# A change to a kernel

A Trainium2 kernel in Tile. Each change is traced through the code before it is run; then its result is given, and at the end why.

## The inputs

From the reference program:

~~~python
D_MODEL = 1024
BATCH = 1
SEQ = 512
DEPTH = 2
HEAD_DIM = 64
EPS = 1e-6
NEG_INF = -1e30
A_HEADS = 8
A_BRANCHES = ((128, 1), (512, 4), (2048, 16))
T5_BUCKETS = 32
T5_MAX_DIST = 1024
B_HEADS = 8
B_Q_RANK = 768
B_KV_RANK = 256
B_NOPE = 64
B_ROPE = 32
B_V = 64
ROPE_BASE = 10000.0
ATTN_BLOCK = 128
C_GROUPS = 8
C_GROUP_W = 64
C_CHUNK = 128
C_WIDTH = C_GROUPS * C_GROUP_W
D_HEADS = 8
GRID_W = 64
NA_ROWS = 8
NA_COLS = 16
FFN_HIDDEN = -(-8 * D_MODEL // (3 * 256)) * 256
A_WIDTH = A_HEADS * HEAD_DIM
D_WIDTH = D_HEADS * HEAD_DIM
EVEN_IN = 3 * A_WIDTH + B_Q_RANK + B_KV_RANK + B_ROPE
EVEN_MIX = A_WIDTH + B_HEADS * B_V
ODD_IN = 2 * C_WIDTH + 3 * D_WIDTH
ODD_MIX = C_WIDTH + D_WIDTH
N_EVEN = (DEPTH + 1) // 2
N_ODD = DEPTH // 2
DEPTH_2 = 1
HEAD_SIZE = 64
D_RWKV = D_MODEL
N_HEADS_RWKV = D_RWKV // HEAD_SIZE
DECAY_RANK = 64
AAA_RANK = 64
GATE_RANK = 128
VRES_RANK = 32
D_CONV = D_MODEL
CONV_WIDTH = 31
D_FF = 4 * D_MODEL
RMS_EPS = 1e-6
LN_EPS = 1e-5
DEPTH_3 = 1
def setup_inputs(seed=0):
    out = dict(first_inputs(seed))
    for name, value in second_inputs(seed + 1).items():
        if name != "x":
            out[name + "_2"] = value
    for name, value in third_inputs(seed + 2).items():
        if name != "x":
            out[name + "_3"] = value
    return out
def setup_inputs(seed=0):
    import zlib
    import numpy as np
    out = dict(_drawn_inputs(seed))
    spreads = {}
    factors = {'w_decay_up_2': 5.265,
     'k_k_2': 2.712,
     'gn_gain_2': 4.637,
     'gn_bias_2': 8.0,
     'conv_b_2': 8.0,
     'conv_ln_gain_2': 4.426,
     'conv_ln_bias_2': 8.0,
     'rel_bias_3': 6.65,
     'norm_mix_g_3': 3.576,
     'm_conv_w_3': 3.237,
     'm_conv_b_3': 200.0,
     'm_norm_g_3': 27.861,
     'da_lambda_3': 8.0,
     'da_norm_g_3': 25.915,
     'norm_ffn_g_3': 4.461,
     'ffn_conv_b_3': 4.79,
     'norm_ple_g_3': 200.0,
     'w_ple_gate_3': 28.744,
     'norm_final_g_3': 24.369,
     'p_3': 8.0,
     'w_ple_3': 8.0}
    for name, (base, spread) in spreads.items():
        noise = np.random.default_rng([zlib.crc32(name.encode()), seed]).standard_normal(out[name].shape)
        drawn = base * np.exp(spread * noise) if base else spread * noise
        out[name] = __import__('jax').numpy.asarray(drawn.astype(out[name].dtype))
    for name, factor in factors.items():
        out[name] = (out[name] * factor).astype(out[name].dtype)
    return out
~~~

## The kernel

This version passes the check below. Parts that the changes do not touch are left out, as marked.

~~~python
import math
from contextlib import ExitStack
import numpy as np
import concourse.bass as bass
import concourse.tile as tile
from concourse import mybir
F32 = mybir.dt.float32
F32R = mybir.dt.float32r
I32 = mybir.dt.int32
AF = mybir.ActivationFunctionType
ALU = mybir.AluOpType
AX = mybir.AxisListType
PSUM = bass.MemoryType.PSUM
T = 512
# ... lines 15 to 19 left out
class Prog:
    def __init__(self, tc, ctx, a, dbg=None):
# ... lines 22 to 30 left out
        self.lo_on = "v"
# ... lines 32 to 51 left out
    def tmp(self, name, parts=128):
        return self.sp.tile([parts, T], F32, tag="tmp", name=name, bufs=3)
# ... lines 54 to 56 left out
        if self.dbg is not None and name in self.dbg:
            ap_or_fn(self.dbg[name])
    def params(self, group, items):
# ... lines 60 to 63 left out
        stages = [self.tmp(f"parst_{group}{i}")[:, 0:128] for i in range(nt)]
# ... lines 65 to 84 left out
    def wsplit(self, n, width, loads, perm=None):
# ... lines 86 to 88 left out
        with self.tc.high_priority():
            raw = self.wp.tile([128, n, width], F32, tag="raw", name="raw")
            for dst, src in loads:
                nc.sync.dma_start(out=dst(raw), in_=src)
            for k in range(0, n, m):
                r = raw[:, k:min(n, k + m), :]
                hi = self.wp.tile([128, min(m, n - k), width], F32R, tag="whi", name="whi", bufs=4)
                lo = self.wp.tile([128, min(m, n - k), width], F32R, tag="wlo", name="wlo", bufs=4)
                parts.append((hi, lo))
                eng = nc.gpsimd if self.lo_on[self.n_slab % len(self.lo_on)] == "p" else nc.vector
# ... lines 99 to 103 left out
    def mm3(self, ps, whi, wlo, xhi, xlo, start, stop):
        nc = self.nc
        first = self.mm(ps, lhsT=whi, rhs=xhi, start=start, stop=False)
        self.mm(ps, lhsT=whi, rhs=xlo, start=False, stop=False)
        self.mm(ps, lhsT=wlo, rhs=xhi, start=False, stop=stop)
        return first
    def mm(self, *a, **k):
        i = self.nc.tensor.matmul(*a, **k)
        if self.rec is not None:
            self.rec.append(i)
        return i
    def tp(self, *a, **k):
        i = self.nc.tensor.transpose(*a, **k)
        if self.rec is not None:
            self.rec.append(i)
        return i
    def seg(self, *name):
        self.rec = None if name == (None,) else self.segs.setdefault(name, [])
    def issue_after(self, ins, earlier):
        self.tc.add_manual_dep(ins.ins, earlier.ins.name,
                               mybir.DependencyInfo(mybir.DependencyClass.NoSync, mybir.DependencyReason.DATA),
                               reason="issue order")
    def queue_after_sum(self, ins, k):
        if self.norm_ins is not None and k == self.norm_k:
            self.issue_after(ins, self.norm_ins)
            self.norm_ins = None
    def slab(self, W, k0, n, ranges, perm=None):
        width = sum(w for _, w in ranges)
        loads, off = [], 0
        for c0, w in ranges:
            loads.append((lambda t, off=off, w=w: t[:, :, off:off + w],
# ... lines 135 to 175 left out
    def split(self, t, c, pool=None, tag="h", gain=None):
        nc = self.nc
        hi, lo = self.hbuf(c, pool, tag)
        if gain is None:
            nc.scalar.copy(hi, t)
            nc.vector.tensor_tensor(out=lo, in0=t, in1=fr(hi), op=ALU.subtract)
        else:
            nc.scalar.activation(out=hi, in_=t, func=AF.Copy, scale=gain)
            self.split_ins = nc.vector.scalar_tensor_tensor(out=lo, in0=t, scalar=gain, in1=fr(hi), op0=ALU.mult, op1=ALU.subtract)
        return hi, lo
    def sqadd(self, ss, t, c, scale=1.0):
        nc = self.nc
        if c == 0:
            nc.scalar.activation(out=ss, in_=t, func=AF.Square, scale=scale)
        else:
            sq = self.sq("sq")
            nc.scalar.activation(out=sq, in_=t, func=AF.Square, scale=scale)
            (nc.gpsimd if c < 4 else nc.vector).tensor_tensor(out=ss, in0=ss, in1=sq, op=ALU.add)
    def sumsq(self, tiles, scale=None, before=None, ends=1):
# ... lines 195 to 200 left out
        for c, t in enumerate(tiles):
            sc = scale(c) if scale else 1.0
            if c < n - ends:
                self.sqadd(ss, t, c, scale=sc)
            else:
                self.nc.scalar.activation(out=last, in_=t, func=AF.Square, scale=sc)
        return [ss, last][:1 + ends]
    def colsum(self, sss, after=None):
# ... lines 209 to 211 left out
        for i, ss in enumerate(sss):
            for b in range(NB):
                first = i == 0 and b == 0
                self.sum_ins = self.mm(ps[:, 0:8] if first else ps[:, b * 2:b * 2 + 2],
                                                lhsT=ss[:, b * 128:(b + 1) * 128],
                                                rhs=self.one_z if first else self.ones[:, 0:2],
                                                start=first, stop=i == len(sss) - 1 and b == NB - 1)
                if after is not None:
                    self.issue_after(self.sum_ins, after)
# ... lines 221 to 260 left out
    def norm_in(self, gain):
        act = {}
        def before(c):
            act[c] = self.split(self.x[c], c, gain=self.col(gain[0], gain[1] + c))
# ... lines 265 to 286 left out
def fm_groups(c0, n, per=4, last=()):
    out, m = [], 0
    sizes = [per] * ((n - sum(last)) // per) + list(last)
    for k in sizes:
        out.append(([(c0 + m * 128, k * 128)], [(m + i, i * 128, 128) for i in range(k)]))
        m += k
    return out
class Block1:
    def attn_pools(self, st):
        tc = self.tc
        self.ap = st.enter_context(tc.tile_pool(name="attn", bufs=1))
        self.app = st.enter_context(tc.tile_pool(name="attnp", bufs=2))
    def attend(self, scores, bias, vt, po):
        nc = self.nc
        for q0 in (0, 2):
            PTs = []
            for e in range(2):
                PT = self.app.tile([128, NB, T // 2], F32, tag="PT", name="PT", bufs=4)
                PTs.append(PT)
                for qb in (q0, q0 + 1):
# ... lines 307 to 311 left out
                    if bias is not None:
                        nc.vector.tensor_tensor_reduce(out=p, in0=ps, in1=bias(e, qb), scale=1.0, scalar=3.0e38,
                                                       op0=ALU.add, op1=ALU.min, accum_out=mn)
                        nc.scalar.activation(out=p, in_=p, func=AF.Exp, scale=-1.0, bias=mn, accum_out=den)
                    else:
                        nc.vector.tensor_reduce(out=mn, in_=ps, axis=AX.X, op=ALU.min)
                        nc.scalar.activation(out=p, in_=ps, func=AF.Exp, scale=-1.0, bias=mn, accum_out=den)
# ... lines 319 to 321 left out
                    else:
                        nc.scalar.activation(out=p, in_=p, func=AF.Copy, scale=den)
# ... lines 324 to 335 left out
    def evac_v(self, v, y):
        nc = self.nc
        def f(b, ps, c0=0):
            nc.scalar.activation(out=v[:, b, c0:c0 + ps.shape[-1]], in_=ps, func=AF.Copy, scale=y[:, b:b + 1])
        return f
    def toeplitz_table(self, tab, onehot, add, nh, name):
# ... lines 342 to 346 left out
        for c in range(0, n, T):
            w = min(T, n - c)
            oh, ad, o = self.tmp("oh")[0:32, 0:w], self.tmp("ad")[0:nh, 0:w], self.tmp("o")[0:nh, 0:w]
# ... lines 350 to 368 left out
    def layer0(self):
        nc, a, tc = self.nc, self.a, self.tc
        with ExitStack() as st:
# ... lines 372 to 374 left out
            W = a["ev_w_in"][0]
# ... lines 376 to 381 left out
            kt = [ap.tile([128, T], F32, name=f"k{h}") for h in range(4)]
# ... lines 383 to 390 left out
            def ev_k(m, ps):
                nc.vector.tensor_tensor(out=kt[m], in0=ps, in1=R, op=ALU.mult)
# ... lines 393 to 399 left out
            def ev_c(m, ps):
                if m == 8:
                    t = self.tmp("kpe")
# ... lines 403 to 405 left out
                t = self.tmp("cq")
                nc.vector.tensor_tensor(out=t, in0=ps, in1=R, op=ALU.mult)
                if m < 6:
                    cq[m] = self.split(t, m, ap, "c", self.col("ev_q_gain", m))
                    self.sqadd(ssq, t, m)
                else:
                    cq[m] = self.split(t, m, ap, "c", self.col("ev_kv_gain", m - 6))
                    self.sqadd(sskv, t, m - 6)
            gr = fm_groups(1536, 8)
            gr.append(([(2560, 32)], [(8, 0, 32)]))
# ... lines 416 to 423 left out
            for m in range(4):
                Th = [self.toeplitz(tabA, 2 * m + e, 127, 896, "toep") for e in range(2)]
                def sc(e, qb, ps):
                    self.mm(ps, lhsT=qz[2 * m + e][:, qb * 128:(qb + 1) * 128], rhs=kt[m], start=True, stop=True)
# ... lines 428 to 430 left out
                mix[m] = self.split(po, m)
            self.dump("a_out", lambda d: [nc.sync.dma_start(out=d[i], in_=fr(mix[i][0])) for i in range(4)])
            qh, kh = {}, {}
            def ev_uq(tid, ps):
# ... lines 435 to 441 left out
                sh = self.tmp("rsh")
                nc.scalar.copy(sh, ps)
                t = self.tmp("rt")
                nc.vector.tensor_tensor(out=t, in0=ps, in1=CR, op=ALU.mult)
                sw = self.tmp("rsw")
# ... lines 447 to 484 left out
            for m in range(4):
# ... lines 486 to 489 left out
                mix[4 + m] = self.split(po, 4 + m)
            self.dump("b_out", lambda d: [nc.sync.dma_start(out=d[i], in_=fr(mix[4 + i][0])) for i in range(4)])
            self.gemm_fm(a["ev_w_out"][0], 4, [mix[4 + i] for i in range(4)], fm_groups(0, 8, last=LAST), self.resid)
    def rope(self, t, C, S):
        nc = self.nc
        sw = self.tmp("kswap")[64:96, :]
# ... lines 496 to 501 left out
    def ffn_swiglu(self, layer, extra=None):
# ... lines 503 to 505 left out
        with self.tc.tile_pool(name="ffn", bufs=1) as fp:
            if extra is not None:
                extra = extra(fp)
            for c0, n in ((0, 12), (12, 10)):
                hid = {}
                part = {}
                def ev(tid, ps):
# ... lines 513 to 515 left out
                    if kind == "g":
                        nc.scalar.activation(out=t, in_=t, func=AF.Silu)
                        part[c] = t
                        if extra is not None and c % 4 == 0:
                            next(extra)
                    else:
                        nc.gpsimd.tensor_tensor(out=t, in0=t, in1=part[c], op=ALU.mult)
                        hid[c] = self.split(t, c, fp, "hid")
                groups = []
                for c in range(0, n, 2):
                    f = (c0 + c) * 128
                    groups.append(([(f, 256), (2816 + f, 256)],
# ... lines 528 to 530 left out
    def layer1(self):
# ... lines 532 to 542 left out
        with ExitStack() as st:
# ... lines 544 to 546 left out
            W = a["od_w_in"][0]
# ... lines 548 to 563 left out
            def ev_vs(b, ps):
                nc.scalar.activation(out=v[:, b, :], in_=ps, func=AF.Gelu_apprx_tanh, scale=y[:, b:b + 1])
# ... lines 566 to 588 left out
            kt = [ap.tile([128, T], F32, name=f"k{h}") for h in range(4)]
# ... lines 590 to 594 left out
            Rn = self.tmp("Rn")
# ... lines 596 to 600 left out
            def ev_k(m, ps):
                nc.vector.tensor_tensor(out=kt[m], in0=ps, in1=R, op=ALU.mult)
            def ev_u(m, ps):
                t = self.tmp("nu")
# ... lines 605 to 610 left out
            for m in range(4):
# ... lines 612 to 617 left out
                t = self.tmp("sg")
# ... lines 619 to 623 left out
                mix[m] = self.split(t, m)
# ... lines 625 to 628 left out
            for h in range(8):
# ... lines 630 to 634 left out
                B = app.tile([128, 3, 8, 32], F32, tag="B", name="B", bufs=2)
                for t in range(3):
                    nc.gpsimd.tensor_tensor(out=B[:, t], in0=U[:, :, 16 - 8 * t:48 - 8 * t],
                                            in1=mask[:, t, :].rearrange("p (a m) -> p a m", m=32), op=ALU.add)
                PTs[h % 2] = []
                for cb, s0 in enumerate((0, 8, 24, 32)):
                    ps = self.ps("s", "ps_s")
                    self.mm(ps[:, 0:256], lhsT=qz[h][:, cb * 128:(cb + 1) * 128],
                                     rhs=kt[h // 2].rearrange("p (a c) -> p a c", c=64)[:, :, s0:s0 + 32], start=True, stop=True)
# ... lines 644 to 646 left out
                    nc.vector.tensor_tensor_reduce(out=p, in0=ps[:, 0:256], in1=B[:, (cb + 1) // 2 if cb < 3 else 2].rearrange("p a m -> p (a m)"),
                                                   scale=1.0, scalar=3.0e38, op0=ALU.add, op1=ALU.min, accum_out=mn)
                    nc.scalar.activation(out=p, in_=p, func=AF.Exp, scale=-1.0, bias=mn, accum_out=den)
# ... lines 650 to 652 left out
                    else:
                        nc.scalar.activation(out=p, in_=p, func=AF.Copy, scale=den)
# ... lines 655 to 658 left out
                    PTs[h % 2].append(PT)
# ... lines 660 to 678 left out
class Block2:
    def ada(self, pool):
# ... lines 681 to 684 left out
        for g in range(6):
# ... lines 686 to 694 left out
            for m0 in range(0, 8, 4):
# ... lines 696 to 698 left out
                nc.vector.tensor_reduce(out=self.mod[:, g * 8 + m0:g * 8 + m0 + 4],
                                        in_=ps.rearrange("p (m c) -> p m c", m=4), axis=AX.X, op=ALU.add)
            gs = slice(g * 8, g * 8 + 8)
            nc.vector.tensor_tensor(out=self.mod[:, gs], in0=self.mod[:, gs], in1=self.col("ada_b_2", g * 8, 8), op=ALU.add)
            yield
    def modulated(self, R, A, sh):
        nc = self.nc
        act = []
        for c in range(8):
            t = self.tmp("h")
# ... lines 709 to 713 left out
            act.append((hi, lo))
        return act
    def double_norm(self, gain, eps1, eps2):
        nc = self.nc
        g2 = self.sp.tile([128, 8], F32, tag="gq", name="g2", bufs=1)
        g = self.col(gain, 0, 8)
        nc.vector.tensor_tensor(out=g2, in0=g, in1=g, op=ALU.mult)
# ... lines 721 to 724 left out
        nc.vector.tensor_copy(e[:, 11:12], g2[:, 7:8])
# ... lines 726 to 728 left out
        with self.tc.high_priority():
            for c in range(8):
                sq = s1 if c == 0 else self.tmp("sqn")
                nc.scalar.activation(out=sq, in_=self.x[c], func=AF.Square)
                if c == 0:
                    nc.vector.tensor_scalar(out=s2, in0=s1, scalar1=g2[:, 0:1], scalar2=None, op0=ALU.mult)
                elif c < 7:
                    nc.vector.tensor_tensor(out=s1, in0=s1, in1=sq, op=ALU.add)
                    nc.vector.scalar_tensor_tensor(out=s2, in0=sq, scalar=g2[:, c:c + 1], in1=s2, op0=ALU.mult, op1=ALU.add)
            for t, r in ((s1, e[:, 1:3]), (s2, e[:, 0:2]), (sq, e[:, 10:12])):
                for b in range(NB):
                    first = t is s1 and b == 0
                    self.mm(ps[:, 0:8] if first else ps[:, b * 2:b * 2 + 2], lhsT=t[:, b * 128:(b + 1) * 128],
                                     rhs=e[:, 1:9] if first else r, start=first, stop=t is sq and b == NB - 1)
# ... lines 743 to 748 left out
        def y1(after):
            w = self.sp.tile([128, NB], F32, tag="rs_v", name="rs_v1")
            self.issue_after(nc.vector.tensor_copy(w, v[:, :, 0]), after)
# ... lines 752 to 760 left out
    def block2(self, act, y1):
        nc, a, tc = self.nc, self.a, self.tc
        W = a["w_in_2"][0]
# ... lines 764 to 767 left out
        with ExitStack() as st:
# ... lines 769 to 776 left out
            rp = rst.enter_context(tc.tile_pool(name="rwkv", bufs=1))
# ... lines 778 to 784 left out
            def ev_low(m, ps):
                xs = self.shift(ps, 24 + m, self.tmp("xs_low"))
                if m == 0:
                    tw = rp.tile([128, T], F32, tag="tw", name="tw")
                    alo = rp.tile([128, T], F32, tag="alo", name="alo")
# ... lines 790 to 806 left out
            self.zC = rp.tile([128, 2, 8, 32], F32, name="zC")
            self.zT = rp.tile([128, 8, 64], F32, name="zT")
# ... lines 809 to 830 left out
                    t = rp.tile([128, 2, T], F32R, tag=("ar", "KB", "VU")[c - 2], name="ya", bufs=2)
# ... lines 832 to 841 left out
                return rp.tile([128, T], F32, tag=("zC", "zT")[i], name="yl") if i < 2 else self.rot("yl")
            def y_load(c):
# ... lines 844 to 849 left out
                else:
                    gt, tag = self.tmp("gt"), None
                nc.sync.dma_start(out=gt, in_=g_d[c])
                yt = low["y7"]
                if c < 7:
                    yt = rp.tile([128, T], F32, tag=tag, name="yl") if tag else self.tmp("yt")
                    nc.sync.dma_start(out=yt, in_=y_d[c])
                return gt, yt
            def y_gate(c0, n):
                glo = low["glo"]
                yl = low["yl"]
                if c0 == 7:
                    yl.append(y_load(7))
                w_of = self.slab(a["w_gate_up_2"][0], 0, 1, [(c0 * 128, n * 128)])
                for c in range(c0, c0 + n):
# ... lines 865 to 867 left out
                    gt, yt = yl[c]
                    nc.vector.scalar_tensor_tensor(out=gt, in0=yt, scalar=self.col("gn_bias_2", c), in1=gt,
# ... lines 870 to 880 left out
                        self.x[c] = rp.tile([128, T], F32, tag=("tw", "alo", "E", "kE")[c - 4], name="xt")
                    nc.sync.dma_start(out=self.x[c], in_=x_d[c])
            def split_z():
                for c in range(8):
                    actm[8 + c] = self.split(z[c], c)
            def filler(f):
                with tc.high_priority(offset=self.fill_offset):
# ... lines 888 to 891 left out
                    elif f[0] == "m":
                        for c in range(int(f[1]), int(f[1]) + int(f[2])):
                            gt = self.tmp("gz")
# ... lines 895 to 897 left out
                        self.gate_tiles(W, act, 8 + int(f[1]), int(f[2]), g_d)
                    elif f[0] == "z":
                        self.gate_tiles(W, act, 8 + int(f[1]), int(f[2]), None, z)
                    elif f[0] == "y" and len(f) == 3:
                        y_gate(int(f[1]), int(f[2]))
                    else:
# ... lines 904 to 922 stand in the diff
                for q in {6: (6, 5, 5, 6, 6), 7: (7, 7, 7)}.get(p, (p, p - 1)):
                    if q >= 0:
                        low["y7"] = next(steps[q])
                if p < 7:
# ... lines 927 to 933 stand in the diff
                    self.rwkv_invert(P)
                if p < 6:
                    end = self.in_turn(p, end)
# ... lines 937 to 958 stand in the diff
            while k < 24 and t >= step * k:
                out += self.segs.get(("C", p, k), [])
                k += 1
            out.append(i)
            t += w
        while k < 24:
            out += self.segs.get(("C", p, k), [])
            k += 1
        for a, b in zip(([end] if end is not None else []) + out, out if end is not None else out[1:]):
            self.issue_after(b, a)
        return out[-1]
    def shift(self, ps, mcol, out):
# ... lines 971 to 973 left out
        nc.scalar.activation(out=pp[:, 1:T + 1], in_=ps, func=AF.Copy, scale=self.col("mu_shift_2", mcol))
# ... lines 975 to 978 left out
        return self.rp.tile([128, T], F32, tag="rot", name=name, bufs=6)
# ... lines 980 to 982 left out
    def rwkv_prep(self, W, act, p, low):
        nc, a, tc, rp = self.nc, self.a, self.tc, self.rp
# ... lines 985 to 995 left out
        self.seg("w", p)
# ... lines 997 to 1007 left out
        for b in range(NB):
            self.mm(ps[:, b * 128:(b + 1) * 128], lhsT=sT[:, b * 128:(b + 1) * 128], rhs=self.tri,
                             start=True, stop=True)
        E = rp.tile([128, 8, 65], F32, tag="E", name="E")
        nc.gpsimd.memset(E[:, :, 0:1], 1.0)
# ... lines 1013 to 1019 stand in the diff
            got[tid] = self.shift(ps, {"r": 0, "k": 8, "v": 16}[tid] + p, self.rot("xs_" + tid))
        self.gemm_fm(W, 0, act, [([(p * 128, 128), (1024 + p * 128, 128), (2048 + p * 128, 128)],
                                  [("k", 128, 128), ("r", 0, 128), ("v", 256, 128)])], ev)
        r, k, v = got["r"], got["k"], got["v"]
        yield
        self.seg("kn", p)
        kk = self.rot("kk")
        nc.scalar.activation(out=kk, in_=k, func=AF.Copy, scale=self.col("k_k_2", p))
        sq = self.rp.tile([128, T], F32, tag="ct", name="kksq", bufs=2)
        nc.scalar.activation(out=sq, in_=k, func=AF.Square, scale=self.col("k_k_2", p))
# ... lines 1030 to 1037 left out
        t = self.rp.tile([128, T], F32, tag="ct", name="ka", bufs=2)
        nc.scalar.activation(out=t, in_=at, func=AF.Identity, scale=self.col("k_a_2", p), bias=self.nka[:, p:p + 1])
        nc.vector.scalar_tensor_tensor(out=k, in0=t, scalar=1.0, in1=k, op0=ALU.add, op1=ALU.mult)
        nc.scalar.copy(c8(sq), y8.unsqueeze(2).to_broadcast([128, 8, 64]))
        self.seg("kt", p)
        ps = self.psp("ps_kt")
# ... lines 1044 to 1049 stand in the diff
                                       op0=ALU.mult, op1=ALU.mult)
        nc.vector.tensor_tensor(out=ar[:, :, 0::3, :], in0=c42(c8(r)), in1=c42(E[:, :, 1:65]), op=ALU.mult)
        nc.gpsimd.tensor_tensor(out=kk, in0=kk, in1=at, op=ALU.mult)
        kE = rp.tile([128, 8, 128], F32, tag="kE", name="kE")
        nc.vector.tensor_tensor(out=kE[:, :, 0:64], in0=c8(k), in1=c8(Ei), op=ALU.mult)
        nc.vector.tensor_tensor(out=kE[:, :, 64:128], in0=c8(kk), in1=c8(Ei), op=ALU.mult)
        MLR = rp.tile([128, 2, 4, 4, 64], F32, tag="MLR", name="MLR", bufs=2)
        arc, MLRc = ar.rearrange("p b (c s) t -> p (b c) (s t)", c=2), MLR.rearrange("p e b (c s) t -> p e (b c) (s t)", c=2)
        self.seg("M", p)
# ... lines 1059 to 1073 left out
        nc.gpsimd.tensor_tensor(out=kE, in0=kE, in1=GC.unsqueeze(2).to_broadcast([128, 8, 128]), op=ALU.mult)
        KB = rp.tile([128, 8, 128], F32, tag="KB", name="KB", bufs=2)
# ... lines 1076 to 1080 left out
        VUz = rp.tile([128, 8 * 128 + 64], F32, tag="VU", name="VU", bufs=2)
        VU = VUz[:, 0:1024].rearrange("p (c m) -> p c m", m=128)
# ... lines 1083 to 1094 left out
        yield dict(p=p, Ld=Ld, ar=arc, KB=KB, VU=VU, MLR=MLR, MLRc=MLRc, GC=GC, bon=bon)
    def cdma(self, **kw):
        self.nc.scalar.dma_start(**kw)
    def rwkv_invert(self, P):
        nc, tc, rp, p = self.nc, self.tc, self.rp, P["p"]
        L = rp.tile([128, 32, 32], F32, tag="uL", name="uL")
        X = rp.tile([128, 8, 32], F32, tag="uX", name="uX")
        nc.gpsimd.memset(X, 0.0)
# ... lines 1103 to 1105 left out
        for h in range(4):
            nc.gpsimd.memset(X.rearrange("p a b -> p (a b)")[h * 32:h * 32 + 32, h:256:36], 1.0)
        nc.gpsimd.memset(L.rearrange("p a b -> p (a b)")[:, 0:1024:33], 1.0)
        tm = rp.tile([128, 576], F32, tag="uT", name="uT")
        M = rp.tile([128, 4, 8, 8], F32, tag="uM", name="uM")
        Lf, Mf = L.rearrange("p s t -> p (s t)"), M.rearrange("p g s t -> p (g s t)")
        def prod(out, x, y, dims):
            n = int(np.prod(dims))
            tv = tm[:, 0:n].rearrange({2: "p (a b) -> p a b", 3: "p (a b c) -> p a b c"}[len(dims)],
                                      **dict(zip("bc", dims[1:])))
            nc.vector.tensor_tensor(out=tv, in0=x, in1=y, op=ALU.mult)
# ... lines 1117 to 1123 stand in the diff
            nc.vector.tensor_tensor(out=tv, in0=st(u, su), in1=st(v, sv), op=ALU.mult)
            nc.vector.tensor_tensor(out=st(o, n1[0][0]), in0=st(o, n1[0][0]), in1=tv, op=ALU.add)
        for x, y in (((0, [0, 4], [1, 4]), (4, [1, 4], [8, 4])), ((4, [0, 4], [1, 4]), (36, [1, 4], [8, 4]))):
            for s in range(4):
                tv = tm[:, s * 64:s * 64 + 64].rearrange("p (g t k) -> p g t k", g=4, t=4)
                nc.vector.tensor_tensor(out=tv, in0=sub(Mf, x[0] + 8 * s, [64, 4], *x[1:]), in1=sub(Mf, y[0], [64, 4], *y[1:]), op=ALU.mult)
            nc.vector.tensor_reduce(out=sub(Mf, 4, [8, 4], [64, 4], [1, 4]),
                                    in_=tm[:, 0:256].rearrange("p (s g t k) -> p s g t k", s=4, g=4, t=4), axis=AX.X, op=ALU.add)
        for g in range(4):
            w = 8 * g
            for j in range(g):
                i0, s0 = 2 * j, 8 * j
                prod(X[:, i0:i0 + 2, w:w + 8], X[:, i0:i0 + 2, s0:w].unsqueeze(2).to_broadcast([128, 2, 8, w - s0]),
                     sub(Lf, 32 * s0 + w, [0, 2], [1, 8], [32, w - s0]), [2, 8, w - s0])
# ... lines 1138 to 1143 stand in the diff
        for e in range(2):
            for blk in range(2):
                o = 64 * e + 32 * blk
                self.cdma(out=DT[o:o + 32, :, 32 * blk:32 * blk + 32],
                          in_=d[e * 8:e * 8 + 8, blk].rearrange("u i h t -> (i h) u t"))
        C, T1 = self.zC, self.zT
        for q in range(2):
            nc.scalar.copy(C[64 * q:64 * q + 32, :, q::2, :], P["MLR"][64:96, :, :, 1 + q, 32:64])
        self.seg("D", p)
# ... lines 1153 to 1155 left out
        D = rp.tile([128, 4, 2, 32], F32, tag="uD", name="D")
        nc.scalar.copy(D, ps.rearrange("p (c e t) -> p c e t", c=4, e=2)[:, :, :, 0:32])
        self.seg("T", p)
        ps = self.ps("i", "ps_T")
        for e in range(2):
            for c in range(8):
                self.mm(ps[64 * e + 32:64 * e + 64, c * 32:(c + 1) * 32], lhsT=C[:, e, c, :],
                                 rhs=D[:, c // 2, e, :], start=True, stop=True)
# ... lines 1164 to 1166 left out
        self.seg("X", p)
# ... lines 1168 to 1175 left out
        X = rp.tile([128, 4, 64], F32, tag="XO", name="XO", bufs=2)
        nc.scalar.copy(X[64:128], DT[0:64, 0::2, :])
        nc.scalar.copy(X[0:64], DT[64:128, 1::2, :])
        P["XT"] = lambda e, c: (DT[64 * e:64 * e + 64, c, :] if e != c % 2 else X[64 * (1 - e):64 * (1 - e) + 64, c // 2, :])
    def rwkv_steps(self, P, y_d):
        nc, rp, p = self.nc, self.rp, P["p"]
        ar, KB, VU, MLR, MLRc, GC, XT = (P[n] for n in ("ar", "KB", "VU", "MLR", "MLRc", "GC", "XT"))
        S = rp.tile([128, 128], F32, tag="S", name="S")
# ... lines 1184 to 1190 left out
        def from_v(c):
            i = self.mm(psP[:, c % 4, :], lhsT=MLRc[:, 0, c], rhs=bass.AP(
                tensor=VU.tensor, offset=VU.offset + 128 * c, ap=[list(VU.ap[0]), [1024 - 128 * c, 2], [1, 64]]), start=True, stop=False)
            if c:
                self.issue_after(i, last[0])
            self.mm(psP[:, c % 4, up], lhsT=MLRc[:, 1, c], rhs=VU[:, c, up], start=False, stop=False)
        self.seg("C", p, 0)
        from_v(0)
        for c in range(8):
            self.seg("C", p, 3 * c)
# ... lines 1201 to 1203 left out
            self.seg("C", p, 3 * c + 1)
# ... lines 1205 to 1208 left out
            self.seg("C", p, 3 * c + 2)
            if c < 7:
                pss = self.ps("st", "ps_s")
                self.mm(pss[:, 0:128], lhsT=KB[:, c, :], rhs=VU[:, c, :], start=True, stop=True)
                for h in halves:
                    nc.vector.scalar_tensor_tensor(out=S[h, h], in0=S[h, h], scalar=GC[h, c:c + 1], in1=pss[h, h],
                                                   op0=ALU.mult, op1=ALU.add)
                from_v(c + 1)
        yield
        self.seg("y", p)
# ... lines 1219 to 1228 left out
        nc.vector.tensor_reduce(out=m8, in_=yv, axis=AX.X, op=ALU.add)
# ... lines 1230 to 1234 left out
        nc.vector.tensor_reduce(out=v8, in_=sq, axis=AX.X, op=ALU.add)
# ... lines 1236 to 1238 left out
        yield
        self.seg("yt", p)
# ... lines 1241 to 1248 left out
        yield y2
    def conv_tiles(self, W, act, c, n, z):
        nc, rp = self.nc, self.rp
        sg = {}
        def ev(tid, ps):
            kind, i = tid
            if kind == "b":
                g = sg[i] = rp.tile([128, T + 30], F32, tag="glu", name="glu", bufs=3)
                nc.gpsimd.memset(g[:, 0:30], 0.0)
                nc.scalar.activation(out=g[:, 30:], in_=ps, func=AF.Sigmoid)
                return
            g = sg[i]
            nc.vector.tensor_tensor(out=g[:, 30:], in0=g[:, 30:], in1=ps, op=ALU.mult)
# ... lines 1262 to 1271 stand in the diff
                nc.gpsimd.tensor_tensor(out=self.zsum, in0=z[0], in1=z[1], op=ALU.add)
            else:
                nc.gpsimd.tensor_tensor(out=self.zsum, in0=self.zsum, in1=z[i], op=ALU.add)
        inv = self.inv_last
        f = 3328 + c * 128
# ... lines 1277 to 1279 left out
    def gate_tiles(self, W, act, g, n, g_d, z=None):
        nc = self.nc
        def ev(m, ps):
            t = self.tmp("gs")
# ... lines 1284 to 1290 left out
    def conv_mean(self, z):
# ... lines 1292 to 1294 left out
        M = self.bcast(m)
        self.zsum = self.sp.tile([128, T], F32, tag="ss", name="zss")
        for c in range(8):
            nc.vector.tensor_tensor(out=z[c], in0=z[c], in1=M, op=ALU.subtract)
            self.sqadd(self.zsum, z[c], c)
    def conv_norm(self, z):
        nc = self.nc
        _, R = self.rstd(self.zsum, 1024, 1e-5, after=self.last_mm)
        for c in range(8):
            nc.vector.tensor_tensor(out=z[c], in0=z[c], in1=R, op=ALU.mult)
            nc.scalar.activation(out=z[c], in_=z[c], func=AF.Silu, scale=self.col("conv_ln_gain_2", c),
                                 bias=self.col("conv_ln_bias_2", c))
        self.dump("yb", lambda d: [nc.sync.dma_start(out=d[i], in_=z[i]) for i in range(8)])
    def ffn_relu2(self):
# ... lines 1309 to 1318 left out
        with self.tc.tile_pool(name="ffn2", bufs=1) as fp:
            for c0, n in ((0, 12), (12, 12), (24, 8)):
                hid = {}
                def ev(c, ps):
# ... lines 1323 to 1325 left out
                    hid[c] = self.split(t, c, fp, "hid")
                self.gemm_fm(a["w_ff_in_2"][0], 0, act, fm_groups(c0 * 128, n), ev)
                self.gemm_fm(a["w_ff_out_2"][0], c0, [hid[c] for c in range(n)], fm_groups(0, 8, last=LAST if c0 == 24 else ()), res)
class Block3:
    def lam(self):
        nc, a = self.nc, self.a
        lv = self.tmp("lv")[:, 0:256].rearrange("p (a b) -> p a b", a=4)
        nc.scalar.dma_start(out=lv.rearrange("p a b -> p (a b)"),
                            in_=a["da_lambda_3"].rearrange("o a b -> o (a b)").to_broadcast([128, 256]))
        pr = self.tmp("lvp")[:, 0:128].rearrange("p (a b) -> p a b", a=2)
        nc.vector.tensor_tensor(out=pr, in0=lv[:, 0::2, :], in1=lv[:, 1::2, :], op=ALU.mult)
        s = self.sp.tile([128, 2], F32, name="lvs", bufs=1)
        nc.vector.tensor_reduce(out=s, in_=pr, axis=AX.X, op=ALU.add)
# ... lines 1339 to 1343 left out
    def conv_taps(self, ps, R, name, wcol, bcol, taps, out, bufs=2):
        nc = self.nc
        pp = self.qp.tile([128, T + taps - 1], F32, tag=name, name=name, bufs=bufs)
        nc.gpsimd.memset(pp[:, 0:taps - 1], 0.0)
        nc.vector.tensor_tensor(out=pp[:, taps - 1:], in0=ps, in1=R, op=ALU.mult)
        nc.scalar.activation(out=out, in_=pp[:, 0:T], func=AF.Identity, scale=wcol(0), bias=bcol)
        for j in range(1, taps):
            nc.vector.scalar_tensor_tensor(out=out, in0=pp[:, j:j + T], scalar=wcol(j), in1=out, op0=ALU.mult, op1=ALU.add)
    def block3_mix(self):
        nc, a, tc = self.nc, self.a, self.tc
        W = a["w_in_3"][0]
# ... lines 1355 to 1360 left out
        act = [self.split(self.x[c], c, gain=gg[:, c:c + 1]) for c in range(8)]
# ... lines 1362 to 1367 left out
        with ExitStack() as st:
            ap = self.ap = self.qp = st.enter_context(tc.tile_pool(name="b3", bufs=1))
# ... lines 1370 to 1376 left out
            kt = [ap.tile([128, T], F32, name=f"dk{h}") for h in range(4)]
# ... lines 1378 to 1380 left out
            def ev_if(m, ps):
                t = self.tmp("mif")
# ... lines 1383 to 1400 left out
            def ev_mv(b, ps):
                nc.scalar.activation(out=mv[:, b, :, 0:128], in_=ps.rearrange("p (h d) -> p h d", h=4), func=AF.Copy,
                                     scale=y12[:, b:b + 1])
# ... lines 1404 to 1408 left out
            def ev_dk(m, ps):
                nc.vector.tensor_tensor(out=kt[m], in0=ps, in1=R12, op=ALU.mult)
            def ev_g(m, ps):
                t = self.tmp("gs3")
# ... lines 1413 to 1422 left out
            fill = {"q": lambda: self.gemm_fm(W, 0, act, fm_groups(2056, 4), ev_dq),
# ... lines 1424 to 1427 left out
            for i, f in enumerate(["q", "k", "v", "0", "1 2", "3", "", ""]):
                if i < 4:
                    hms.append(self.mlstm_head(i, gt, qk, mv, mo))
                else:
                    hds.append(self.diff_head(i - 4, tabD, qz, kt, dv, nlam))
                for n in f.split():
                    with tc.high_priority(offset=self.fill_offset):
                        fill[n]()
            for h in range(4):
                mix[h] = self.split(hms[h], h)
            for h in range(4):
                mix[4 + h] = self.split(hds[h], 4 + h, gain=self.dag[:, h:h + 1])
        with tc.tile_pool(name="b3m", bufs=1) as mp:
            mixed = {}
            hold = {}
            def ev_br(tid, ps):
# ... lines 1444 to 1449 left out
                else:
                    nc.gpsimd.tensor_tensor(out=g, in0=g, in1=hold[c], op=ALU.add)
                    mixed[c] = self.split(g, c, mp, "mx")
# ... lines 1453 to 1458 left out
    def mlstm_gates(self, gt):
# ... lines 1460 to 1465 left out
        nc.scalar.activation(out=t, in_=t, func=AF.Exp, scale=-1.0)
# ... lines 1467 to 1487 left out
        for h in range(4):
            XB = self.bcast(x[:, :, h], ap, "XB")
            for i in range(NB):
# ... lines 1491 to 1493 left out
                if i:
                    m2 = self.sp.tile([128, 2], F32, tag="m2", name="m2")
                    nc.vector.tensor_reduce(out=m2[:, 0:1], in_=XB[:, 0:w - 128], axis=AX.X, op=ALU.max)
                    nc.vector.tensor_reduce(out=m2[:, 1:2], in_=j[:, w - 128:w], axis=AX.X, op=ALU.max)
                    nc.vector.tensor_tensor(out=mx[:, i, h:h + 1], in0=m2[:, 0:1], in1=m2[:, 1:2], op=ALU.max)
                else:
                    nc.vector.tensor_reduce(out=mx[:, i, h:h + 1], in_=j[:, 0:w], axis=AX.X, op=ALU.max)
# ... lines 1501 to 1503 left out
        nc.scalar.activation(out=em, in_=em, func=AF.Exp, scale=-1.0)
        gt.update(x=x, mx=mx, em=em)
    def mlstm_head(self, h, gt, qk, mv, mo):
# ... lines 1507 to 1509 left out
        for j in range(NB):
            w = T - 128 * j
            D = ap.tile([128, T], F32, tag="P", name="mD", bufs=6)
            nc.vector.tensor_tensor(out=D[:, 0:128], in0=MB[:, 128 * j:128 * j + 128], in1=gt["causal"][:, 1, :], op=ALU.add)
            nc.scalar.activation(out=D[:, 0:128], in_=D[:, 0:128], func=AF.Exp, scale=-1.0, bias=gt["x"][:, j, h:h + 1])
            if j < NB - 1:
                nc.scalar.activation(out=D[:, 128:w], in_=MB[:, 128 * (j + 1):], func=AF.Exp, scale=-1.0, bias=gt["x"][:, j, h:h + 1])
            ps = self.ps("s", "ps_qk")
            self.mm(ps[:, 0:w], lhsT=qk[4 + h][:, 128 * j:128 * j + 128], rhs=qk[h][:, 128 * j:], start=True, stop=True)
            nc.vector.scalar_tensor_tensor(out=D[:, 0:w], in0=ps[:, 0:w], scalar=128 ** -0.5, in1=D[:, 0:w], op0=ALU.mult, op1=ALU.mult)
            ws.append(D)
# ... lines 1521 to 1550 left out
    def diff_head(self, h, tab, qz, kt, dv, nlam):
# ... lines 1552 to 1559 left out
        for i in range(NB):
            w = 128 * (i + 1)
            pr = []
            for e in range(2):
                ps = self.ps("s", "ps_s")
                self.mm(ps[:, 0:w], lhsT=qz[2 * h + e][:, i * 128:(i + 1) * 128], rhs=kt[h][:, 0:w], start=True, stop=True)
# ... lines 1566 to 1568 left out
                nc.vector.tensor_tensor_reduce(out=p[:, 0:w], in0=ps[:, 0:w], in1=Th[:, 384 - 128 * i:512], scale=1.0, scalar=3.0e38,
                                               op0=ALU.add, op1=ALU.min, accum_out=mn)
                nc.scalar.activation(out=p[:, 0:w], in_=p[:, 0:w], func=AF.Exp, scale=-1.0, bias=mn, accum_out=den)
# ... lines 1572 to 1574 left out
                pr.append((p, den))
            (p1, d1), (p2, d2) = pr
# ... lines 1577 to 1592 left out
    def ffn_conv(self):
        nc, a = self.nc, self.a
        act, y, R = self.norm_in(("norm_ffn_g_3", 0))
        with self.tc.tile_pool(name="ffn3", bufs=1) as fp:
            self.qp = fp
            for c0, n in ((0, 12), (12, 10)):
                hid = {}
                part = {}
                def ev(tid, ps):
# ... lines 1602 to 1605 left out
                    if kind == "g":
                        nc.scalar.activation(out=t, in_=t, func=AF.Gelu_apprx_tanh)
                        part[c] = t
                    else:
                        nc.gpsimd.tensor_tensor(out=t, in0=t, in1=part[c], op=ALU.mult)
                        hid[c] = self.split(t, c, fp, "hid")
                groups = []
                for c in range(0, n, 2):
                    f = (c0 + c) * 128
                    groups.append(([(2816 + f, 256), (f, 256)],
# ... lines 1616 to 1618 left out
    def ple_in(self, pp):
# ... lines 1620 to 1623 left out
        for c in range(2):
# ... lines 1625 to 1627 left out
            t = self.tmp("pT")
            nc.vector.tensor_copy(t, ps)
            pact.append(self.split(t, c, pp, "p"))
        return pact
    def ple(self, pp, pact):
# ... lines 1633 to 1638 left out
        def ev_g(m, ps):
            t = self.tmp("pg")
# ... lines 1641 to 1645 left out
    def finish(self, dst):
        nc = self.nc
        with self.tc.tile_pool(name="fin", bufs=1) as fp:
            xg, tr = [], {}
            for c in range(8):
                t = fp.tile([128, T], F32, name=f"xg{c}")
                nc.scalar.activation(out=t, in_=self.x[c], func=AF.Copy, scale=self.col("norm_final_g_3", c))
                xg.append(t)
# ... lines 1654 to 1661 left out
            for c0 in (0, 4):
                for b in range(NB):
                    s = slice(c0 * 128, c0 * 128 + T)
                    if b % 2:
                        nc.scalar.activation(out=o[b][:, s], in_=tr[b, c0], func=AF.Copy, scale=y[:, b:b + 1])
# ... lines 1667 to 1737 left out
class Net(Prog, Block1, Block2, Block3):
    def par(self, group, names):
        items = []
        for n in names:
# ... lines 1742 to 1747 left out
            items.append((n, ap, int(np.prod(ap.shape)) // 128))
        self.params(group, items)
    def run(self, out):
        usual = {"s": 2, "t": 1, "o": 1}
        with ExitStack() as st:
# ... lines 1753 to 1757 left out
            self.par("B", PAR_B)
# ... lines 1759 to 1789 left out
~~~

## The check

Each version is built for the chip and then run in the instruction-level simulator with its race detector on. The run must end, and the outputs must be finite and agree with the reference within bounds. A version can fail by a data race, a semaphore race, a deadlock, NaN or inf, wrong values, a read of memory that it has not written, or a refusal by the build. The simulator fills memory that was never written with NaN and refuses most reads of bytes that still belong to an earlier tile. Tile gives a tile its slot at its first write; tiles of one tag take their slots in the order in which the code first writes them, while other ready work may be reordered; a deadlock over slots is found when the kernel is built.

## Change 1, to the kernel above

~~~diff
--- before.py
+++ after.py
@@ -904,19 +904,24 @@
                         {"n": lambda: self.conv_mean(z), "n2": lambda: self.conv_norm(z), "x": reload_x, "s": split_z, "w": lambda: wide_out(range(8, 16), LAST),
                          "p": lambda: (y_glo(), [low["yl"].append(y_load(c)) for c in range(4)]), "q": lambda: [low["yl"].append(y_load(c)) for c in range(4, 6)], "r": lambda: low["yl"].append(y_load(6)),
                          "y7": lambda: (y_gate(7, 1), wide_out([7])), "yw": lambda: wide_out(range(7))}[f]()
-            order = ["c01 g02", "c12", "c31 g22", "c42", "c61 g42", "c71 g62", "h04", "n h44 x p y04 n2 q r y43 m08 s", "x yw y7 w"]
-            self.lo_on = "vpp"
+            order = [("c01", "g02"), ("c11", "c21"), ("c31", "g22"), ("c41", "c51"), ("c61", "g42"), ("c71", "g62"), ("h02", "h22"),
+                     ("n h44 x p y04 n2 q r y43 m08 s", ""), ("x yw y7 w", "")]
+            self.lo_on = "vp"
             self.n_psp = 0
-            def fill(p):
-                self.seg("F", p)
-                for f in order[p + 1].split():
+            self.taps = []
+            def fill(p, part):
+                self.seg("F", p, part)
+                for f in order[p + 1][part].split():
                     filler(f)
             prep = {p: self.rwkv_prep(W, act, p, low) for p in range(8)}
             next(prep[0])
+            next(prep[0])
             P = next(prep[0])
             next(prep[1])
+            next(prep[1])
             self.rwkv_invert(P)
-            fill(-1)
+            fill(-1, 0)
+            fill(-1, 1)
             end, steps = None, {}
             for p in range(8):
                 steps[p] = self.rwkv_steps(P, y_d)
@@ -927,7 +932,10 @@
                     P = next(prep[p + 1])
                 if 0 < p < 6:
                     next(steps[p - 1])
-                fill(p)
+                fill(p, 0)
+                if p < 6:
+                    next(prep[p + 2])
+                fill(p, 1)
                 if p < 6:
                     next(prep[p + 2])
                 if p < 7:
@@ -937,22 +945,18 @@
             self.lo_on = "v"
             self.seg(None)
             late = [i for n, l in self.segs.items() for i in l if (n[0] in ("C", "F") and n[1] > 5) or (n[0] in ("y", "yt") and n[1] >= 5)
-                    or (n[0] in ("kn", "kt", "M", "D", "T", "X") and n[1] > 6)]
+                    or (n[0] in ("M", "D", "T", "X") and n[1] > 6)]
             for i in late:
                 self.issue_after(i, end)
             rst.close()
     def in_turn(self, p, end):
         g = lambda *n: [(i, {"w": 0.25, "G": 0.23, "F": 0.23, "kn": 0.12, "kt": 0.11, "M": 0.1, "D": 0.11, "T": 0.06, "X": 0.06,
                              "y": 0.1, "yt": 0.1}[n[0]]) for i in self.segs.get(n, [])]
-        F, G = g("F", p), g("G", p + 2)
-        cut = lambda l, us: (l[:int(us / 0.23)], l[int(us / 0.23):])
-        f0, F = cut(F, 1.5)
-        f1, F = cut(F, 4.0)
-        f2, F = cut(F, 8.0)
-        f3, F = cut(F, 4.0)
-        G, g2 = G[:-14], G[-14:]
-        B = (g("y", p - 1) + f0 + g("kn", p + 1) + f1 + g("kt", p + 1) + f2 + g("M", p + 1) + f3 + g("yt", p - 1) + F + g("w", p + 2) + G +
-             g("D", p + 1) + g2[:7] + g("T", p + 1) + g2[7:] + g("X", p + 1))
+        cut = lambda l, *us: [l[int(a / 0.23):int(b / 0.23)] for a, b in zip((0,) + us, us + (1e9,))]
+        a0, a1, a2 = cut(g("F", p, 0), 5, 8)
+        b0, b1, b2, b3, b4 = cut(g("F", p, 1), 3, 6, 8.5, 9.8)
+        B = (g("y", p - 1) + a0 + g("M", p + 1) + a1 + g("yt", p - 1) + a2 + g("w", p + 2) + g("G", p + 2) + b0 + g("kn", p + 2) +
+             b1 + g("kt", p + 2) + b2 + g("D", p + 1) + b3 + g("T", p + 1) + b4 + g("X", p + 1))
         step = sum(w for _, w in B) / 24
         out, t, k = [], 0.0, 0
         for i, w in B:
@@ -1013,7 +1017,7 @@
         nc.scalar.activation(out=E[:, :, 1:65], in_=c8(ps), func=AF.Exp)
         Ei = self.rot("Ei")
         nc.scalar.activation(out=Ei, in_=ps, func=AF.Exp, scale=-1.0)
-        GC = rp.tile([128, 8], F32, tag="GC", name="GC", bufs=2)
+        GC = rp.tile([128, 8], F32, tag="GC", name="GC", bufs=3)
         nc.vector.tensor_copy(GC, E[:, :, 64])
         self.seg("G", p)
         def ev(tid, ps):
@@ -1044,6 +1048,7 @@
         for b in range(NB):
             self.tp(ps[:, b * 128:(b + 1) * 128], sq[:, b * 128:(b + 1) * 128], self.ident)
         nc.vector.tensor_tensor(out=kk, in0=kk, in1=ps, op=ALU.mult)
+        yield
         ar = rp.tile([128, 4, 4, 64], F32, tag="ar", name="ar", bufs=2)
         c42 = lambda t: t.rearrange("p (b c) t -> p b c t", c=2)
         nc.vector.scalar_tensor_tensor(out=ar[:, :, 1:3, :], in0=c42(c8(kk)), scalar=-1.0, in1=c42(E[:, :, 0:64]),
@@ -1117,7 +1122,7 @@
             self.inv_last = nc.vector.tensor_reduce(out=out, in_=tv, axis=AX.X, op=ALU.add)
         def sub(t, off, *dims):
             return bass.AP(tensor=t.tensor, offset=t.offset + off, ap=[list(t.ap[0])] + [list(x) for x in dims])
-        nc.vector.tensor_copy(M, sub(Lf, 0, [264, 4], [32, 8], [1, 8]))
+        first = nc.vector.tensor_copy(M, sub(Lf, 0, [264, 4], [32, 8], [1, 8]))
         for (o, n1), (u, su), (v, sv) in (((2, [[1, 2]]), (1, 0), (10, 1)), ((3, [[8, 2]]), (2, 8), (19, 0))):
             tv = tm[:, 0:16].rearrange("p (g b c) -> p g b c", g=4, b=2)
             st = lambda off, s: sub(Mf, off, [64, 4], [36, 2], [s, 2])
@@ -1138,6 +1143,11 @@
             n = 2 * g + 2
             prod(X[:, 0:n, w:w + 8], X[:, 0:n, w:w + 8].unsqueeze(2).to_broadcast([128, n, 8, 8]),
                  sub(Mf, 64 * g, [0, n], [1, 8], [8, 8]), [n, 8, 8])
+        k = len(self.taps) // 2
+        if self.taps:
+            self.issue_after(first, self.taps[k - 1])
+            self.issue_after(self.taps[k], self.inv_last)
+        self.taps = []
         d = tc.dram_tile([16, 2, 8, 4, 32], F32, name=f"dram_DT{p}")
         self.cdma(out=d.rearrange("u b i h t -> h (u b) i t"), in_=X)
         DT = self.zD[p % 2]
@@ -1262,10 +1272,16 @@
             cw = lambda j: self.col("conv_w_2", j * 8 + i)
             nc.scalar.activation(out=z[i], in_=g[:, 0:T], func=AF.Identity, scale=cw(0), bias=self.col("conv_b_2", i))
             for j in range(1, 31):
+                if i % 2:
+                    pr = self.tmp("tap")
+                    nc.scalar.activation(out=pr, in_=g[:, j:j + T], func=AF.Copy, scale=cw(j))
+                    nc.gpsimd.tensor_tensor(out=z[i], in0=z[i], in1=pr, op=ALU.add)
+                    continue
                 tap = nc.vector.scalar_tensor_tensor(out=z[i], in0=g[:, j:j + T], scalar=cw(j), in1=z[i],
                                                      op0=ALU.mult, op1=ALU.add)
                 if j == 1:
                     self.issue_after(tap, inv)
+                self.taps.append(tap)
             if i == 0:
                 self.zsum = self.sp.tile([128, T], F32, tag="ss", name="zs")
             elif i == 1:
~~~

### Trace

1. Hunks in order.
 - `order`: nine pairs replace eleven space-separated strings; conv tiles come one per call; `lo_on` becomes "vp"; `self.taps` is new; `fill(p, part)` records under ("F", p, part).
 - Prologue and loop: one more `next` per `prep`.
 - `late`: drops kn and kt.
 - `in_turn`: new PE order.
 - `GC`: bufs 2 to 3.
 - `rwkv_prep`: a `yield` after kt.
 - `rwkv_invert`: names `first`, adds two order edges, clears `taps`.
 - Conv: odd tiles go through tag "tmp" (3 slots) on ScalarE and GpSimd.

2. Generator count. `rwkv_prep` now stops after G, after kt, and at `yield dict(...)`. prep[0] gets three calls, the third giving P. prep[1] gets two, then `P = next(prep[p + 1])` at p=0 is its third. At p=0 prep[2] gets two calls, and its third at p=1. At p=5 prep[7] gets two; at p=6 its third. No call lands on the wrong yield.

3. `order` indices. p=-1 reads ("c01","g02"), p=0 ("c11","c21"), p=5 ("h02","h22"), p=7 the ninth entry. Tiles 0 to 7 each appear once. Gates g02, g22, g42, g62 cover eight, and h02, h22, h44 cover eight, as h04 and h44 did. An empty string splits to no filler. `conv_mean` ("n") comes at p=6, after c71 at p=4.

4. `cut`. With (5, 8) the zip gives (0,5), (5,8), (8,1e9): three lists. With four cuts it gives five. The slices are contiguous, so each F instruction appears exactly once in B. The keys ("F", p, 0) and ("F", p, 1) match `seg`.

5. Is some PE instruction both in a chain and in `late`? kn(p+2) and kt(p+2) run to 7 at p=5, hence inside the last chain; leaving them in `late` would have ordered them after `end`, a cycle. They are removed. M, D, T, X of 7 stay late, and the chains use only p+1 up to 6. `n[1] > 5` still catches ("F",6,0). Consistent.

6. Does the PE chain contradict first-write order of PSUM tags? The traced order at p is C(p), y(p-1), M(p+1), yt(p-1), F0, w, G, F1, kn, kt, D, T, X. The chain differs only in F (and the already interleaved C). a0 ahead of M: the old chain put f0, f1, f2 ahead of M although F was traced later, so gemm tiles and M tiles do not share a tag in a blocking way. b3 and b4 after D and T: the old chain did that with G's last 14 matmuls, also `gemm_fm`, while D was traced after G. b1 after kn and kt: f0 stood ahead of kn while traced after it, which shared slots would have made hard to build. The tag lines of `gemm_fm` and `psp` are left out, so this stays an inference.

7. Tap edges. invert(0) finds `taps` empty, and the guard skips it. Before invert(1), `taps` holds c0's 30 and c2's 30, so k=30: `first` follows c0's last tap, and c2's first tap follows `inv_last`. Could invert(1) need c2? It reads L from M(1) and tiles uL, uX, uT, uM; none comes from the conv. invert(2): only c3 ran, empty. invert(3): c4, k=15; taps 0 to 14 precede `first`, and c4's gemm is F(2,0), entirely before w(4) on PE. Its j=1 tap follows invert(2), already done. invert(4) with c6 is the same shape; at inverts 5 to 7 the list is empty. All ends are on VectorE, so a NoSync edge is meaningful there. No cycle.

8. glu slots (3). From c3 on a conv tile needs a slot that an earlier one has left, whichever is free. c2's taps end after invert(1), c4's after invert(3); c3, the first such tile, is traced after invert(1), c5 need not wait for c4, c6 and c7 are traced after invert(3), and nothing in those inverts needs the waiter.

9. Odd taps. `g[:, j:j + T]` at j=30 ends at 542, the width of glu. ScalarE Copy with a [128,1] scale and a GpSimd fp32 add, all in SBUF, are legal. z[i] is first written by the Identity activation. Each `pr` is written whole and read once. The separate rounding is fp32-sized.

10. Is there a loop through "tmp"? At p=2, c5 is in part 1: 48 matmuls, about 11 by the 0.23 weights, so its tail follows kn(4), kt(4), D(3) and T(3) on PE. If kn, kt or the inverse used "tmp" after c5's 30 tiles, a cycle would form. The printed lines there use tags such as "rot", "ct", "uL", "uD" and "XO", not "tmp"; lines 1030 to 1037 and 1168 to 1175 are among those left out. Nothing printed makes it happen.

11. Lifetimes across the moved kn and kt. `bon` depends on the updated k, and every line from that update to `self.seg("M", p)` is printed without it, so it is still made after the second yield. Of the "ct" tiles, sT and kksq end by kt; `t` (ka) is used again after the second yield. E (one slot) is written for p+2 after M(p+1) has read it. GC with three slots holds p, p+1, p+2, at 32 more bytes. "rot" (6): kk is now allocated before y(p) rather than after, with `at`, Ei, k, r, v live. The vector readers of Ei, k, r and kk need no y(p) result, so those slots free without it; y's own tags are left out.

12. Weighing. Counts, indices, chains and tap edges close on printed lines. The riskiest new access is the order edge from an early tap to a later inverse, closed by the fact that the early tap and its gemm need nothing from that inverse. What remains is a build-time slot cycle through "tmp" or "rot" in unprinted lines. The forecast is a pass, with deadlock as the main alternative.

Verdict before the run: it passes the check (chance of passing: 73 in 100).

### Result

The version passed the check. It also gave the right result on a Trainium2 chip.

## Why change 1 passed

A near version deadlocked:

~~~text
DeadlockException: Deadlock detected!
Tile yl_16686 (needed by I-16687, InstDMACopy from kernel.py::882) is waiting for a slot of tag 'zC' of pool 'rwkv' (bufs=1); all of that tag's slots are held by zC_10964.
Tile yl_16688 (needed by I-16689, InstDMACopy from kernel.py::882) is waiting for a slot of tag 'zT' of pool 'rwkv' (bufs=1); all of that tag's slots are held by zT_10965.
Tile S_16216 (needed by I-16217, InstMemset from kernel.py::1194) is waiting for a slot of tag 'S' (without tag= or offset=, a tile's tag is its name) of pool 'rwkv' (bufs=1); all of that tag's slots are held by S_15540.
[cut]
~~~

From that version to this one:

~~~diff
--- before.py
+++ after.py
@@ -946,5 +946,5 @@
             self.seg(None)
             late = [i for n, l in self.segs.items() for i in l if (n[0] in ("C", "F") and n[1] > 5) or (n[0] in ("y", "yt") and n[1] >= 5)
-                    or (n[0] in ("kn", "kt", "M", "D", "T", "X") and n[1] > 6)]
+                    or (n[0] in ("M", "D", "T", "X") and n[1] > 6)]
             for i in late:
                 self.issue_after(i, end)
~~~

The easiest place to break was the overlap between the `in_turn` chain and `late`. The added `yield` and the second `next(prep[p + 2])` move kn and kt one turn earlier, so `in_turn` now places `g("kn", p + 2)` and `g("kt", p + 2)`. Its last call is at p=5 (`if p < 6`), so kn and kt of 7 lie inside that chain, which links each entry to the one before and returns `out[-1]` as `end`.

`late` then runs `self.issue_after(i, end)`. An entry both in the chain and in `late` would have to follow `end` while `end` follows it: a cycle. The line that prevents it is `or (n[0] in ("M", "D", "T", "X") and n[1] > 6)`. The chain places those four only for p+1, at most 6. The C and F groups caught by `n[1] > 5` are in no chain, nor are y and yt from 5, since the chain stops at p-1 = 4.

The near version differs only by keeping "kn" and "kt" there, and the build reported a deadlock. Its message names slot waits on `zC`, `zT` and `S`, not the ordering edges. These are likely stalls behind the cycle; the printed message does not name the pair. The rule, that order edges must form no cycle, follows from the code.

The trace in hindsight. The forecast was right. Step 5 decided it: it names kn and kt of 7 in the chain at p=5 and "a cycle" if `late` kept them, which the near version confirms. Two steps are false in a detail. Step 1 says nine pairs replace "eleven space-separated strings"; the old `order` has nine strings. Step 6 says "b1 after kn and kt"; in `B`, b1 stands after kn but before kt, and b2 is the first part after kt. The other counts hold on recounting: 60 taps and k=30 at invert(1), 30 taps and k=15 at invert(3), 48 matmuls weighing 11.04, and 32 more bytes for GC.

Steps 6 and 10 left slot questions open because of left-out lines; step 11 rests on left-out lines for what `bon` reads and for the tags of y. The pass settles that no slot cycle through "tmp" or "rot" stops this build.

To carry over. When a generator gains a yield and some of its instruction groups enter an ordering chain one turn earlier, recheck every later list that orders groups after the chain's end: a group in both makes a cycle.
